# A change to a kernel

A Trainium2 kernel in raw Bass for eight cores. Each change is traced through the code before it is run; then its result is given, and at the end why.

## The inputs

From the reference program:

~~~python
D_MODEL = 1024
BATCH = 8
SEQ = 2048
DEPTH = 1
DEC_BATCH = 128
DEC_SEQ = 8
N_MEM = 256
D_A = 384
D_B = 384
N_XHEADS = 4
XHEAD_DIM = 64
D_X = N_XHEADS * XHEAD_DIM
D_MIX = D_A + D_B + D_X
CONV_A = 3
CONV_B = 31
SPLIT_SIZES = (D_A, D_A, D_A, D_A, D_B, D_B, D_B, D_X, D_X)
D_IN = 4 * D_A + 3 * D_B + 2 * D_X
EPS = 1e-6
def setup_inputs(seed: int = 0) -> dict:
    key = jax.random.key(seed)
    ks = jax.random.split(key, 24)
    f32 = jnp.float32
    nrm = lambda k, shape, s: jax.random.normal(k, shape, f32) * s
    return {
        "x_prompt": nrm(ks[0], (BATCH, SEQ, D_MODEL), 1.0),
        "x_sample": nrm(ks[1], (DEC_BATCH, DEC_SEQ, D_MODEL), 1.0),
        "state_conv_a": nrm(ks[2], (DEPTH, DEC_BATCH, CONV_A - 1, D_A), 1.0),
        "state_conv_b": nrm(ks[3], (DEPTH, DEC_BATCH, CONV_B - 1, D_B), 0.5),
        "cache_mem_k": nrm(ks[4], (DEPTH, DEC_BATCH, N_MEM, N_XHEADS, XHEAD_DIM), 1.0),
        "cache_mem_v": nrm(ks[5], (DEPTH, DEC_BATCH, N_MEM, N_XHEADS, XHEAD_DIM), 1.0),
        "mem_prompt": nrm(ks[6], (BATCH, N_MEM, D_MODEL), 1.0),
        "g_norm": 1.0 + nrm(ks[7], (DEPTH, D_MODEL), 0.02),
        "w_in": nrm(ks[8], (DEPTH, D_MODEL, D_IN), D_MODEL ** -0.5),
        "w_conv_a": nrm(ks[9], (DEPTH, CONV_A, D_A), CONV_A ** -0.5),
        "b_conv_a": nrm(ks[10], (DEPTH, D_A), 0.01),
        "w_conv_b": nrm(ks[11], (DEPTH, CONV_B, D_B), CONV_B ** -0.5),
        "b_conv_b": nrm(ks[12], (DEPTH, D_B), 0.01),
        "ln_g": 1.0 + nrm(ks[13], (DEPTH, D_B), 0.02),
        "ln_b": nrm(ks[14], (DEPTH, D_B), 0.01),
        "w_out": nrm(ks[15], (DEPTH, D_MIX, D_MODEL), D_MIX ** -0.5),
        "g_mem": 1.0 + nrm(ks[16], (DEPTH, D_MODEL), 0.02),
        "w_mem_k": nrm(ks[17], (DEPTH, D_MODEL, D_X), D_MODEL ** -0.5),
        "w_mem_v": nrm(ks[18], (DEPTH, D_MODEL, D_X), D_MODEL ** -0.5),
        "g_final": 1.0 + nrm(ks[19], (D_MODEL,), 0.02),
    }
~~~

## The kernel

This version passes the check below. Parts that the changes do not touch are left out, as marked.

~~~python
import numpy as np
import concourse.bass as bass
import concourse.mybir as mybir
from concourse.bass_utils import run_bass_kernel_spmd
from contextlib import ExitStack
F32 = mybir.dt.float32
BF16 = mybir.dt.bfloat16
AF = mybir.ActivationFunctionType
ALU = mybir.AluOpType
AXX = mybir.AxisListType.X
EPS = 1e-6
NCORES = 8
COL = {"bg": 0, "cg": 384, "v": 768, "za": 1152, "ab": 1536, "gb": 1920, "zb": 2304, "q": 2688, "zx": 2944}
CHUNKS = [(g, j) for j in range(3) for g in ("gb", "ab")] + [("q", 0), ("q", 1), ("zx", 0), ("zx", 1)]
CHUNKS += [("zb", j) for j in range(3)] + [(g, j) for j in range(3) for g in ("cg", "v", "za", "bg")]
CH = {c: i for i, c in enumerate(CHUNKS)}
MUL = {"ab": 0.5, "q": 0.125}
# ... lines 18 to 21 left out
PREP = [("p", 0, t) for t in range(4)] + [("s", 0, 0), ("m", 0, 0), ("m", 0, 1)]
PREP += [("p", b, t) for b in (1, 2, 3) for t in range(4)]
NP = {k: i for i, k in enumerate(PREP)}
S = "s"
OUT = [(b, t) for b in (0, 1, 2) for t in range(4)] + [(S, 0)] + [(3, t) for t in range(4)]
NO = {k: i for i, k in enumerate(OUT)}
NEXT = [PREP[7:11], PREP[11:15], PREP[15:19], []]
LAST_HALVES = (slice(0, 512), slice(512, 1024))
# ... lines 30 to 32 left out
S_BANKS = [("s_" + g, [(g, j) for j in range(3)]) for g in ("gb", "ab")] + [("s_qz", [("q", 0), ("q", 1), ("zx", 0), ("zx", 1)])]
S_BANKS += [("s_" + g, [(g, j) for j in range(3)]) for g in ("zb", "cg", "v", "za", "bg")]
ACT_S = ["tanh", "q", "zb", "cg", "za", "conv", "lnsilu"]
# ... lines 36 to 60 left out
    def wait_ge(self, sem, n):
        if n > self.seen.get(sem.name, 0):
            self.seen[sem.name] = n
            self.engine.wait_ge(sem, n)
def build_nc():
# ... lines 66 to 76 left out
    cols = din("cols", (128, C_END))
# ... lines 78 to 84 left out
    yp = dout("yp", (2048, 1024))
    ys = dout("ys", (128, 1024))
# ... lines 87 to 97 left out
    with ExitStack() as es:
# ... lines 99 to 102 left out
        win = T("win", (128, 25, 8, 128), BF16)
        wout = T("wout", (128, 8, 1024), BF16)
        hT = [T("hT%d" % i, (128, 8, 512), BF16) for i in range(2)]
# ... lines 106 to 159 left out
        ubuf_s = hT[1][:].rearrange("p a b -> p (a b)")[:, 0:3 * UW].rearrange("p (j w) -> p j w", w=UW)
# ... lines 161 to 174 left out
        v_xh, v_ht, v_resid, v_norm, v_win, v_mem = sem("x_scaled"), sem("h_copy"), sem("resid"), sem("y_norm"), sem("w_cast_dve"), sem("mem_v")
# ... lines 176 to 180 left out
        d_idf, d_gfin, d_cst, d_sca, d_scb, d_wout, d_zero = (sem("dma_" + n) for n in ("ident", "gfin", "cst", "sca", "scb", "wout", "zero"))
# ... lines 182 to 185 left out
        d_y = [sem("dma_y%d" % i) for i in range(4)]
# ... lines 187 to 194 left out
        def x_tile(k):
            n = NP[k]
# ... lines 197 to 203 left out
        def x_res(k):
            n = NO[k]
            return stg[:, n % 4, :], d_res[n % 4], 16 * (n // 4 + 1)
# ... lines 207 to 221 left out
        def bank_read(k):
            s = k[0]
            if s == "gb":
                return c_tanh, by3(*k[1:])
            if s == "ab":
# ... lines 227 to 231 left out
            if s == "zb":
# ... lines 233 to 253 left out
            if s == "out":
                return v_resid, 2 * NO[k[1:3]] + k[3] + 1
            if s == "ht":
                return v_ht, NP[k[1:]] + 1
# ... lines 258 to 269 left out
            return {"s_gb": (c_s, ACT_S["tanh"]), "s_ab": (v_s, DVE_S["glu32"]), "s_qz": (c_s, ACT_S["q"]), "s_zb": (c_s, ACT_S["zb"]),
                    "s_cg": (c_s, ACT_S["cg"]), "s_v": (v_s, DVE_S["cgv"]), "s_za": (c_s, ACT_S["za"]), "s_bg": (v_s, DVE_S["bg"]),
                    "s_conv": (c_s, ACT_S["conv"]), "s_lnst": (v_s, DVE_S["lnvar"]), "s_ln": (v_s, DVE_S["lnx"])}[s]
        def free_bank(on, *key):
            i = bank.add(*key)
            old = bank.before(*key)
            if old is not None:
                on.wait_ge(*bank_read(old))
            return pb[i]
        def bank_of(*key):
            return pb[bank.slot(*key)]
        def fills(i, *key):
            fill_at[key] = len(fill_at) + 1
            i.then_inc(filled, 1)
        def full(*key):
            return filled, fill_at[key]
        def u_out(e, on, b, j):
            if b == S:
# ... lines 288 to 292 left out
        def u_in(e, on, b):
            n = {0: 1, S: 1, 1: 2, 2: 3, 3: 4}[b]
            if b == S:
                on.wait_ge(*full("out", 0, 3, 1))
            elif b:
                on.wait_ge(*full("out", b - 1, 3, 1))
            if b == 1:
                on.wait_ge(*full("s_conv"))
                on.wait_ge(d_uw0[2], 16)
            for j in range(3):
                on.wait_ge((d_uw0 if b == 0 else d_uw)[j], 16 * n)
                for t in range(4):
                    q = slice(32 * t, 32 * t + 32)
                    if b == S:
                        src = uds[128 * j:128 * j + 128, t:t + 608].rearrange("(g c) w -> c g w", c=32)
                        e.dma_start(out=u4_s[q, j, :, 0:608], in_=src).then_inc(d_u4[j], 16)
                    else:
                        w = 540 - (t == 3)
                        src = ud[128 * j:128 * j + 128, 512 * b + t:512 * b + t + w].rearrange("(g c) w -> c g w", c=32)
                        e.dma_start(out=u4[q, j, :, 0:w], in_=src).then_inc((d_u4 if b else d_u40)[j], 16)
        def tensor_program(pe):
            on = Waits(pe)
            def transposes(kind, b, t):
                p = free_bank(on, "ht", kind, b, t)[:].bitcast(BF16).rearrange("p (k c) -> p k c", c=128)
                n = NP[kind, b, t]
                on.wait_ge(v_idb, 1)
                on.wait_ge(v_xh, n + 1)
# ... lines 320 to 336 stand in the diff
                if b == 0:
                    on.wait_ge(d_u40[j], 64)
                else:
                    on.wait_ge(d_u4[j], 64 * (b + 1))
                for m in range(8):
                    for i4 in range(4):
                        i = pe.matmul(p[32 * i4:32 * i4 + 32, :], lhsT=w4[:, (4 * j + i4) * 8 + m, :], rhs=u4[:, j, i4, 4 * m:4 * m + 512],
                                      start=(m == 0), stop=(m == 7))
                fills(i, "conv", b, j)
            def scores(b, t):
                banks = [free_bank(on, "sc", b, t, hp) for hp in range(2)]
                on.wait_ge(c_q, by2(b, 1))
                on.wait_ge(c_mem, 4)
                for jx in range(2):
                    for hp in range(2):
# ... lines 352 to 354 left out
                        if jx == 1:
                            fills(i, "sc", b, t, hp)
            def turn_p(b, t):
                p = free_bank(on, "pt", b, t)[:].bitcast(BF16).rearrange("p (h c) -> p h c", c=128)
# ... lines 359 to 361 left out
                fills(i, "pt", b, t)
            def weighted(b):
                on.wait_ge(v_pt, by4(b, 3))
                on.wait_ge(v_mem, 2)
                for jx in range(2):
                    p = free_bank(on, "o", b, jx)
# ... lines 368 to 372 left out
                    fills(i, "o", b, jx)
            def ln_stats(b):
                p = free_bank(on, "lnst", b)
# ... lines 376 to 384 left out
                fills(i, "lnst", b)
            def ln_spread(b):
                for key, col, s in (("lnr", 2, g_lnr), ("lnm", 3, v_lnnb)):
                    p = free_bank(on, key, b)
# ... lines 389 to 391 left out
                    fills(i, key, b)
            def out_proj(b, tiles):
                o = outT_s if b == S else outT
                for grp in (tiles,):
                    banks = {(t, half): free_bank(on, "out", b, t, half) for t in grp for half in range(2)}
                    on.wait_ge(d_wout, 16)
                    for ks in ((0, 1, 6, 7), (2, 3, 4, 5)):
                        for t in grp:
                            for half in range(2):
                                for k in ks:
                                    if b == S:
# ... lines 403 to 412 left out
                                if ks[0] == 2:
                                    fills(i, "out", b, t, half)
            def memory_kv():
                for mt in range(2):
                    p = free_bank(on, "mkv", mt)
                    for c in range(4):
                        on.wait_ge(*w_cast(NW["m", c]))
                    on.wait_ge(v_ht, NP["m", 0, 1] + 1)
                    for k in range(8):
                        i = pe.matmul(p[:], lhsT=mT[:, k, mt * 128:(mt + 1) * 128], rhs=wkv[:, :, k, :], start=(k == 0), stop=(k == 7))
                    fills(i, "mkv", mt)
                for jx in range(2):
                    p = free_bank(on, "mkt", jx)
                    for k in range(8):
                        i = pe.matmul(p[:, 0:256], lhsT=wkv[:, jx, k, :], rhs=mT[:, k, :], start=(k == 0), stop=(k == 7))
                    fills(i, "mkt", jx)
            def project_s(key, chunks):
                p = free_bank(on, key)
                on.wait_ge(v_ht, NP["s", 0, 0] + 1)
                for n, c in enumerate(chunks):
                    for k in range(8):
                        i = pe.matmul(p[:, n * 128:(n + 1) * 128], lhsT=win[:, CH[c], k, :], rhs=hT_s[:, k, :], start=(k == 0), stop=(k == 7))
                fills(i, key)
            def conv_s():
                p = free_bank(on, "s_conv")
# ... lines 438 to 443 left out
                fills(i, "s_conv")
            def ln_stats_s():
                p = free_bank(on, "s_lnst")
# ... lines 447 to 451 left out
                fills(i, "s_lnst")
            def ln_spread_s():
                p = free_bank(on, "s_ln")
                on.wait_ge(g_lnrs, 1)
                on.wait_ge(v_s, DVE_S["lnnb"])
                for n in range(2):
                    i = pe.transpose(out=p[:, n * 128:(n + 1) * 128], in_=lnt_s[:, 0, 2 + n:3 + n].to_broadcast([128, 128]), identity=idf[:])
                fills(i, "s_ln")
            def scores_s(g):
                p = free_bank(on, "s_sc", g)
# ... lines 462 to 467 left out
                fills(i, "s_sc", g)
            def turn_p_s(g):
                p = free_bank(on, "s_pt", g)[:].bitcast(BF16).rearrange("p (h c) -> p h c", c=128)
# ... lines 471 to 473 left out
                fills(i, "s_pt", g)
            def weighted_s(g):
                p = free_bank(on, "s_pv", g)
                on.wait_ge(v_pts, g + 1)
                on.wait_ge(d_kv[1], 16 * (g + 1))
                for mc in range(2):
                    for s in range(4):
                        i = pe.matmul(p[32 * s:32 * s + 32, 0:256], lhsT=pT_s[:, mc, 32 * s:32 * s + 32], rhs=skv[:, 1, s, mc * 256:(mc + 1) * 256],
                                      start=(mc == 0), stop=(mc == 1))
                fills(i, "s_pv", g)
            def heads_s(g):
                p = free_bank(on, "s_o", g)
                on.wait_ge(v_om, g + 1)
                for jx in range(2):
                    i = pe.matmul(p[:, jx * 32:(jx + 1) * 32], lhsT=om[:, jx * 128:(jx + 1) * 128], rhs=cst[:, C_SEL:C_SEL + 32], start=True, stop=True)
# ... lines 489 to 501 stand in the diff
                    heads_s(GROUP[b - 1] + 1)
                project(b, "gb", 2)
                project(b, "ab", 2)
                if b == 3:
                    out_proj(S, (0,))
                project(b, "q", 0)
                project(b, "q", 1)
                if b == 1:
# ... lines 510 to 523 stand in the diff
                    memory_kv()
                if g0 is not None:
# ... lines 526 to 533 stand in the diff
                turn_p(b, 0)
                scores(b, 2)
                if g0 is not None:
                    turn_p_s(g0)
                conv(b, 2)
                project(b, "v", 0)
                turn_p(b, 1)
                scores(b, 3)
                if nxt:
                    transposes(*nxt[0])
                project(b, "za", 0)
                if g0 is not None:
                    weighted_s(g0)
                turn_p(b, 2)
                project(b, "bg", 0)
                ln_stats(b)
                if g0 is not None:
                    heads_s(g0)
                project(b, "cg", 1)
# ... lines 553 to 555 left out
                project(b, "v", 1)
                weighted(b)
                project(b, "za", 1)
                project(b, "bg", 1)
# ... lines 560 to 564 left out
                project(b, "cg", 2)
                project(b, "v", 2)
                project(b, "za", 2)
                project(b, "bg", 2)
# ... lines 569 to 579 left out
        def scalar_program(act):
            on = Waits(act)
            E_ORDER = [(hp, jx) for hp in range(2) for jx in range(2)]
            def square_x(kind, b, t):
                k = (kind, b, t)
                n = NP[k]
                x, s, v = x_tile(k)
                on.wait_ge(s, v)
                if xh_before(n) is not None:
                    on.wait_ge(*full("ht", *PREP[xh_before(n)]))
                if n >= 8:
                    on.wait_ge(g_rsn, n - 7)
                act.activation(out=xh_of(n), in_=x, func=AF.Square, accum_out=ssn[:, n % 8:n % 8 + 1]).then_inc(c_ssq, 1)
            def cast_w(i):
                kind, c = WSEQ[i]
                on.wait_ge(*w_loaded(i))
                act.activation(out=win[:, c].rearrange("p k w -> p (k w)"), in_=stg[:, WSLOT[i], :], func=AF.Copy,
                               scale=MUL.get(CHUNKS[c][0], 1.0)).then_inc(c_win, 1)
            def tanh(b, j):
# ... lines 599 to 604 left out
                on.wait_ge(*full("gb", b, j))
                act.activation(out=th[j % 2][:], in_=bank_of("gb", b, j)[:], func=AF.Tanh, scale=0.5).then_inc(c_tanh, 1)
            def copy_q(b, j):
# ... lines 608 to 610 left out
                act.activation(out=qT[:, j, :], in_=bank_of("q", b, j)[:], func=AF.Copy).then_inc(c_q, 1)
            def gate_x(b, j):
# ... lines 613 to 615 left out
                act.activation(out=szx[j][:], in_=bank_of("zx", b, j)[:], func=AF.Silu).then_inc(c_zx, 1)
            def gate_b(b, j):
# ... lines 618 to 621 left out
                on.wait_ge(*full("zb", b, j))
                act.activation(out=szb[j], in_=bank_of("zb", b, j)[:], func=AF.Silu).then_inc(c_zb, 1)
            def copy_cg(b, j):
# ... lines 625 to 630 left out
                act.activation(out=th[j % 2][:], in_=bank_of("cg", b, j)[:], func=AF.Copy).then_inc(c_cg, 1)
            def gate_a(b, j):
# ... lines 633 to 641 left out
                act.activation(out=sza[j % 2][:], in_=bank_of("za", b, j)[:], func=AF.Silu).then_inc(c_za, 1)
            def exps(b, t):
# ... lines 644 to 651 left out
                for hp, jx in E_ORDER:
                    h = 2 * jx + hp
                    on.wait_ge(v_max, 2 * by4(b, t) - 1 + hp)
                    act.activation(out=p_t[:, t % 2, h * 256:(h + 1) * 256], in_=bank_of("sc", b, t, hp)[:, jx * 256:(jx + 1) * 256],
                                   func=AF.Exp, bias=nmx[:, t, hp, jx:jx + 1], accum_out=lsum[:, t, hp, jx:jx + 1]).then_inc(c_exp, 1)
            def conv_out(b, j):
                p = bank_of("conv", b, j)
# ... lines 659 to 664 left out
                if j == 2 and b:
                    on.wait_ge(c_sq2, NO[b - 1, 3] + 1)
# ... lines 667 to 673 left out
            def out_square(b, t):
                n = NO[b, t]
# ... lines 676 to 680 left out
                if b != S:
                    on.wait_ge(*full("lnst", b))
                act.activation(out=yq[2], in_=x_res((b, t))[0], func=AF.Square, accum_out=ss2[:, n % 4:n % 4 + 1]).then_inc(c_sq2, 1)
            def memory_out():
                for mt in range(2):
                    on.wait_ge(*full("mkv", mt))
                    act.activation(out=sza[mt][:], in_=bank_of("mkv", mt)[:], func=AF.Copy).then_inc(c_mem, 1)
                for jx in range(2):
                    on.wait_ge(*full("mkt", jx))
                    act.activation(out=KT[:, jx, :], in_=bank_of("mkt", jx)[:, 0:256], func=AF.Copy).then_inc(c_mem, 1)
                for mt in range(2):
                    on.wait_ge(c_mem, mt + 1)
                    rows = slice(mt * 128, mt * 128 + 128)
                    act.dma_start(out=o_pk[rows, :], in_=sza[mt][:, 0:256]).then_inc(d_pkv[mt], 16)
                    act.dma_start(out=o_pv[rows, :], in_=sza[mt][:, 256:512]).then_inc(d_pkv[mt], 16)
            def front_s():
                on.wait_ge(v_glu, by3(0, 2))
                on.wait_ge(*full("s_gb"))
                act.activation(out=th[0][:, 0:384], in_=bank_of("s_gb")[:, 0:384], func=AF.Tanh, scale=0.5).then_inc(c_s, 1)
                on.wait_ge(*full("s_qz"))
                act.activation(out=szx_s[:], in_=bank_of("s_qz")[:, 256:512].rearrange("p (j w) -> p j w", w=128), func=AF.Silu)
                on.wait_ge(g_set, 5)
                for jx in range(2):
                    for hp in range(2):
                        h, po = 2 * jx + hp, 64 * hp
                        i = act.activation(out=qbd[po:po + 64, jx, :, 8 * h:8 * h + 8],
                                           in_=seqs(bank_of("s_qz")[po:po + 64, jx * 128:(jx + 1) * 128], 8), func=AF.Copy)
                i.then_inc(c_s, 1)
            def gates_s():
                on.wait_ge(*full("o", 0, 1))
                on.wait_ge(*full("s_zb"))
                act.activation(out=szb_s, in_=bank_of("s_zb")[:, 0:384].rearrange("p (j w) -> p j w", w=128), func=AF.Silu).then_inc(c_s, 1)
                on.wait_ge(v_cgv, by3(0, 2))
                on.wait_ge(*full("s_cg"))
                act.activation(out=th[1][:, 0:384], in_=bank_of("s_cg")[:, 0:384], func=AF.Copy).then_inc(c_s, 1)
                on.wait_ge(v_outa, by3(0, 2))
                on.wait_ge(*full("s_za"))
                act.activation(out=sza[0][:, 0:384], in_=bank_of("s_za")[:, 0:384], func=AF.Silu).then_inc(c_s, 1)
            def conv_out_s():
                on.wait_ge(*full("o", 0, 1))
                on.wait_ge(*full("s_conv"))
                for j in range(3):
                    p = bank_of("s_conv")[:, j * 128:(j + 1) * 128]
# ... lines 724 to 726 left out
            def ln_silu_s():
                on.wait_ge(v_s, DVE_S["lnx"])
                for j in range(3):
                    i = act.activation(out=yy_s[:, j, :], in_=yy_s[:, j, :], func=AF.Silu, scale=cst[:, C_LNG + j:C_LNG + j + 1],
                                       bias=cst[:, C_LNB + j:C_LNB + j + 1])
                i.then_inc(c_s, 1)
            def exps_s(g):
# ... lines 734 to 737 left out
                act.activation(out=p_s[:], in_=bank_of("s_sc", g)[:, 0:256], func=AF.Exp, bias=nmx_s[:, g:g + 1],
                               accum_out=lsum_s[:, g:g + 1]).then_inc(c_exps, 1)
            act.dma_start(out=idf[:], in_=ident_d[:, :]).then_inc(d_idf, 16)
            act.dma_start(out=cst[:], in_=cols[:, :]).then_inc(d_cst, 16)
# ... lines 742 to 744 left out
            for t in range(4):
                square_x("p", 0, t)
            on.wait_ge(d_cst, 16)
            for i in range(4):
                cast_w(i)
            for b in range(4):
                g0 = GROUP.get(b)
                nxt = NEXT[b]
                for j in range(3):
                    tanh(b, j)
                    if b == 0 and j < 2:
                        cast_w(4 + j)
                if b == 3:
                    out_square(S, 0)
                if b:
                    for k in nxt[:2]:
# ... lines 761 to 775 stand in the diff
                    square_x(*nxt[1])
                if g0 is not None:
                    exps_s(g0)
                for t in range(3):
                    exps(b, t)
# ... lines 781 to 788 stand in the diff
                gate_a(b, 0)
                copy_cg(b, 1)
                if nxt:
                    square_x(*nxt[3])
                gate_a(b, 1)
                if g0 is not None:
                    exps_s(g0 + 1)
                copy_cg(b, 2)
                ln_silu(b, 0)
                gate_a(b, 2)
                ln_silu(b, 1)
                ln_silu(b, 2)
                if b == 0:
                    gates_s()
                for t in range(4):
                    out_square(b, t)
        def vector_program(dve):
# ... lines 806 to 811 left out
            def scale_x(kind, b, t):
                k = (kind, b, t)
                n = NP[k]
                on.wait_ge(g_rsn, n + 1)
                dve.tensor_scalar(out=xh_of(n), in0=x_tile(k)[0], scalar1=rsn[:, n % 8:n % 8 + 1], scalar2=None,
                                  op0=ALU.mult).then_inc(v_xh, 1)
            def copy_h(kind, b, t):
                k = (kind, b, t)
                src = bank_of("ht", *k)[:].bitcast(BF16).rearrange("p (k c) -> p k c", c=128)
                on.wait_ge(d_cst, 16)
                on.wait_ge(*full("ht", *k))
                if kind == "m":
                    dve.tensor_copy(out=mT[:, :, t * 128:(t + 1) * 128], in_=src).then_inc(v_ht, 1)
                    return
                if kind == "s":
                    dst = hT_s[:]
                else:
                    dst = hT[b % 2][:, :, t * 128:(t + 1) * 128]
# ... lines 830 to 834 left out
                dve.tensor_tensor(out=dst, in0=src, in1=cst[:, C_GN:C_GN + 8].unsqueeze(2).to_broadcast([128, 8, 128]), op=ALU.mult).then_inc(v_ht, 1)
            def cast_w(i):
                kind, c = WSEQ[i]
                on.wait_ge(*w_loaded(i))
                if kind == "w":
                    j = dve.tensor_scalar(out=win[:, c].rearrange("p k w -> p (k w)"), in0=stg[:, WSLOT[i], :], scalar1=MUL.get(CHUNKS[c][0], 1.0), scalar2=None, op0=ALU.mult)
                else:
                    j = dve.tensor_tensor(out=wkv[:, c], in0=stg[:, WSLOT[i], :].rearrange("p (k w) -> p k w", k=8),
                                          in1=cst[:, C_GM:C_GM + 8].unsqueeze(2).to_broadcast([128, 8, 128]), op=ALU.mult)
                j.then_inc(v_win, 1)
            def glu(b, j):
# ... lines 846 to 850 left out
                on.wait_ge(*full("ab", b, j))
                p = bank_of("ab", b, j)
# ... lines 853 to 857 left out
            def score_max(b, t):
                if b:
                    on.wait_ge(c_exp, 4 * by4(b - 1, t))
                for hp in range(2):
                    on.wait_ge(*full("sc", b, t, hp))
                    dve.tensor_reduce(out=nmx[:, t, hp, :], in_=bank_of("sc", b, t, hp)[:].rearrange("p (a m) -> p a m", m=256), axis=AXX,
# ... lines 864 to 872 left out
            def turned_p(b, t):
                if b == 0:
                    on.wait_ge(*w_cast(16))
                    on.wait_ge(*w_cast(11))
                else:
                    on.wait_ge(*full("o", b - 1, 1))
                if b == 1:
                    on.wait_ge(v_s, DVE_S["outb"])
                on.wait_ge(*full("pt", b, t))
                src = bank_of("pt", b, t)[:].bitcast(BF16).rearrange("p (h c) -> p h c", c=128)
                dve.tensor_copy(out=pT[:, :, t * 128:(t + 1) * 128], in_=src).then_inc(v_pt, 1)
# ... lines 884 to 886 left out
            def conv_a_in(b, j):
# ... lines 888 to 893 left out
                n = step(dve.tensor_tensor(out=bv[:, 2:514], in0=th[j % 2][:], in1=bank_of("v", b, j)[:], op=ALU.mult))
                on.wait_ge(v_self, n)
                dve.tensor_copy(out=cvh[:, j, :], in_=bv[:, 512:514]).then_inc(v_cgv, 1)
            def conv_a(b, j):
# ... lines 898 to 909 left out
                dve.tensor_tensor(out=z[:], in0=z[:], in1=bank_of("bg", b, j)[:], op=ALU.mult).then_inc(v_bgz, 1)
# ... lines 911 to 925 left out
            def ln_elem(b):
                pr, pm = bank_of("lnr", b), bank_of("lnm", b)
# ... lines 928 to 939 left out
            def attn_out(b, jx):
# ... lines 941 to 943 left out
                dve.tensor_tensor(out=outT[:, 6 + jx, :], in0=szx[jx][:], in1=bank_of("o", b, jx)[:], op=ALU.mult).then_inc(v_outx, 1)
            def out_norm(b, t):
                n = NO[b, t]
                x = x_res((b, t))[0]
                on.wait_ge(d_gfin, 16)
                on.wait_ge(g_rs2, n + 1)
                for h in LAST_HALVES if (b, t) == (3, 3) else (slice(0, 1024),):
                    dve.scalar_tensor_tensor(out=x[:, h], in0=x[:, h], scalar=rs2[:, n % 4:n % 4 + 1], in1=gfin[:, h], op0=ALU.mult,
                                             op1=ALU.mult).then_inc(v_norm, 1)
            def out_resid(b, t):
                x, s, v = x_res((b, t))
                on.wait_ge(s, v)
                for half in range(2):
                    on.wait_ge(*full("out", b, t, half))
                    h = slice(half * 512, half * 512 + 512)
                    dve.tensor_tensor(out=x[:, h], in0=x[:, h], in1=bank_of("out", b, t, half)[:], op=ALU.add).then_inc(v_resid, 1)
            def glu_s():
# ... lines 961 to 963 left out
                t, p = th[0][:, 0:384], bank_of("s_ab")[:, 0:384]
                for j in range(3):
                    h = slice(j * 128, j * 128 + 128)
# ... lines 967 to 970 left out
            def conv_a_s():
# ... lines 972 to 978 left out
                n = step(dve.tensor_tensor(out=cb_s[:, :, :, 2:10], in0=r4(th[1][:, 0:384]), in1=r4(bank_of("s_v")[:, 0:384]), op=ALU.mult))
# ... lines 980 to 993 left out
                dve.tensor_tensor(out=z, in0=z, in1=bank_of("s_bg")[:, 0:384], op=ALU.mult).then_inc(v_s, 1)
# ... lines 995 to 1000 left out
            def ln_elem_s():
                p = bank_of("s_ln")
                on.wait_ge(*full("s_ln"))
                n = step(dve.tensor_tensor(out=yy_s, in0=yy_s, in1=p[:, 0:128].unsqueeze(1).to_broadcast([128, 3, 128]), op=ALU.mult))
                on.wait_ge(v_self, n)
                dve.tensor_tensor(out=yy_s, in0=yy_s, in1=p[:, 128:256].unsqueeze(1).to_broadcast([128, 3, 128]), op=ALU.add).then_inc(v_s, 1)
            def out_b_s():
                on.wait_ge(c_s, ACT_S["lnsilu"])
                dve.tensor_tensor(out=outT_s[:, 3:6, :], in0=yy_s, in1=szb_s, op=ALU.mult).then_inc(v_s, 1)
            def score_max_s(g):
                on.wait_ge(*full("s_sc", g))
                dve.tensor_reduce(out=nmx_s[:, g:g + 1], in_=bank_of("s_sc", g)[:, 0:256], axis=AXX, op=ALU.max, negate=True).then_inc(v_maxs, 1)
# ... lines 1013 to 1017 left out
            def turned_p_s(g):
# ... lines 1019 to 1021 left out
                dve.tensor_copy(out=pT_s[:], in_=bank_of("s_pt", g)[:].bitcast(BF16).rearrange("p (h c) -> p h c", c=128)[:, 0:2, :]).then_inc(v_pts, 1)
            def mask_o_s(g):
# ... lines 1024 to 1026 left out
                dve.tensor_tensor(out=om[:].rearrange("p (h d) -> p h d", d=64), in0=bank_of("s_pv", g)[:, 0:256].rearrange("p (h d) -> p h d", d=64),
                                  in1=cst[:, C_MASK:C_MASK + 4].unsqueeze(2).to_broadcast([128, 4, 64]), op=ALU.mult).then_inc(v_om, 1)
            def attn_out_s(g):
                on.wait_ge(*full("s_o", g))
                dve.tensor_tensor(out=outT_s[:, 6:8, 32 * g:32 * g + 32], in0=szx_s[:, :, 32 * g:32 * g + 32],
                                  in1=bank_of("s_o", g)[:, 0:64].rearrange("p (j w) -> p j w", w=32), op=ALU.mult).then_inc(v_outxs, 1)
            dve.memset(cvh[:], 0.0)
            on.wait_ge(d_idf, 16)
            dve.tensor_copy(out=idb[:], in_=idf[:]).then_inc(v_idb, 1)
            for t in range(4):
                scale_x("p", 0, t)
                if t:
                    copy_h("p", 0, t - 1)
            copy_h("p", 0, 3)
            cast_w(6)
            for b in range(4):
                g0 = GROUP.get(b)
                nxt = NEXT[b]
                for j in range(3):
                    glu(b, j)
                    if b == 0:
                        cast_w(7 + j)
                    if j == 1 and b - 1 in GROUP:
                        attn_out_s(GROUP[b - 1] + 1)
                if b == 3:
                    out_resid(S, 0)
# ... lines 1053 to 1068 stand in the diff
                    for mt in range(2):
                        on.wait_ge(*full("mkv", mt))
                        on.wait_ge(c_mem, mt + 1)
                        dve.tensor_copy(out=V[:, mt, :], in_=bank_of("mkv", mt)[:, 256:512]).then_inc(v_mem, 1)
                else:
                    for k in nxt[:2]:
                        scale_x(*k)
                if b == 1:
                    y_bf16_s()
                    on.wait_ge(*full("s_lnst"))
# ... lines 1079 to 1097 stand in the diff
                score_max(b, 2)
                turned_p(b, 0)
                norm_p(b, 1)
                if g0 is not None:
                    turned_p_s(g0)
                y_bf16(b, 1)
                conv_a_in(b, 0)
                score_max(b, 3)
                turned_p(b, 1)
                norm_p(b, 2)
                if nxt:
                    copy_h(*nxt[0])
                y_bf16(b, 2)
                if g0 is not None:
                    mask_o_s(g0)
                turned_p(b, 2)
                norm_p(b, 3)
                conv_a(b, 0)
                on.wait_ge(*full("lnst", b))
# ... lines 1117 to 1127 stand in the diff
                    copy_h(*nxt[1])
                    scale_x(*nxt[3])
                for jx in range(2):
                    attn_out(b, jx)
                conv_a_in(b, 1)
                conv_a(b, 1)
                if g0 is not None:
                    score_max_s(g0 + 1)
                ln_elem(b)
                if nxt:
                    copy_h(*nxt[2])
                if g0 is not None:
                    norm_p_s(g0 + 1)
                out_b(b, 0)
                conv_a_in(b, 2)
                conv_a(b, 2)
# ... lines 1144 to 1158 left out
        def pool_program(pool):
            on = Waits(pool)
            own = [0]
            def rsqrt(dst, src, mul, n_src, done):
                pool.tensor_scalar(out=dst, in0=src, scalar1=mul, scalar2=EPS, op0=ALU.mult, op1=ALU.add).then_inc(g_self, 1)
                own[0] += 1
                on.wait_ge(g_self, own[0])
                pool.tensor_tensor(out=dst, in0=dst, in1=nhalf[:, 0:n_src], op=ALU.pow).then_inc(done, 1)
            def rsqrt_x(kind, b, t):
                n = NP[kind, b, t]
                on.wait_ge(c_ssq, n + 1)
                if n >= 8:
                    on.wait_ge(v_xh, n - 7)
                rsqrt(rsn[:, n % 8:n % 8 + 1], ssn[:, n % 8:n % 8 + 1], 1.0 / 1024, 1, g_rsn)
            def taps(j):
                on.wait_ge(d_cst, 16)
                on.wait_ge(g_w4, j)
                c = slice(C_WC4 + 32 * j, C_WC4 + 32 * j + 32)
                pool.tensor_tensor(out=w4[:, 32 * j:32 * j + 32, :], in0=cst[:, C_E4:C_E4 + 32].unsqueeze(1).to_broadcast([128, 32, 32]),
                                   in1=cst[:, c].unsqueeze(2).to_broadcast([128, 32, 32]), op=ALU.mult).then_inc(g_w4, 1)
            def load_wa(i):
                c = slice(13 + 4 * i, 17 + 4 * i)
                pool.dma_start(out=win[:, c].rearrange("p c k w -> p c (k w)"), in_=w_in[:, c, :], max_dma_last_dim=4096).then_inc(d_wa[i], 16)
            def load_kv(g, part):
# ... lines 1183 to 1204 stand in the diff
            on.wait_ge(g_set, 3)
            pool.memset(u4[96:128, :, :, 539:540], 0.0).then_inc(g_set, 1)
            on.wait_ge(g_set, 4)
            pool.memset(qbd[:], 0.0).then_inc(g_set, 1)
            on.wait_ge(g_set, 5)
            pool.dma_start(out=ud_v[:, :, 0:30], in_=zt[:, :, 0:30]).then_inc(d_zero, 16)
            for t in range(4):
                rsqrt_x("p", 0, t)
            on.wait_ge(d_zero, 16)
            for b in range(4):
                g0 = GROUP.get(b)
                nxt = NEXT[b]
                if b == 0:
                    for j in range(3):
# ... lines 1219 to 1227 stand in the diff
                    pool.dma_start(out=wout[:], in_=w_out[:, :, :], max_dma_last_dim=4096).then_inc(d_wout, 16)
                if b == 3:
                    out_round(S)
                    pool.dma_start(out=o_sb_old[:, :, :], in_=scb_rows[:, 8:30, :]).then_inc(d_small[4], 16)
                for k in nxt[:2]:
                    rsqrt_x(*k)
                if b == 1:
                    on.wait_ge(v_s, DVE_S["lnvar"])
                    rsqrt(lnt_s[:, :, 2], lnt_s[:, :, 1], 1.0, 1, g_lnrs)
                if g0 is not None:
                    on.wait_ge(*full("s_sc", g0))
                    load_kv(g0 + 1, 0)
                if nxt:
                    rsqrt_x(*nxt[2])
                if g0 is not None:
# ... lines 1243 to 1259 left out
        def sync_program(sp):
            on = Waits(sp)
            def load_x(kind, b, t):
                k = (kind, b, t)
                n = NP[k]
                x, s, v = x_tile(k)
                if n >= 4:
                    on.wait_ge(v_xh, x_before(n) + 1)
                src = {"p": xp, "m": mem, "s": xs}[kind]
                r = b * 512 + t * 128
                sp.dma_start(out=x, in_=src[r:r + 128, :]).then_inc(s, 16)
            def load_w(i):
                kind, c = WSEQ[i]
                if w_before(i) is not None:
                    on.wait_ge(*w_cast(w_before(i)))
                sp.dma_start(out=stg[:, WSLOT[i], :], in_=(w_in if kind == "w" else w_mem)[:, c, :]).then_inc(d_w[WSLOT[i]], 16)
            def load_res(b, t):
                n = NO[b, t]
                x, s, v = x_res((b, t))
                if n < 4:
                    on.wait_ge(*w_cast(12 + n))
                else:
# ... lines 1282 to 1295 stand in the diff
                load_x(*k)
            for j in range(3):
                u_out(sp, on, S, j)
            on.wait_ge(v_s, DVE_S["glu32"])
# ... lines 1300 to 1305 stand in the diff
                for k in NEXT[b][2:]:
                    load_x(*k)
                if b == 0:
# ... lines 1309 to 1319 stand in the diff
                    u_in(sp, on, S)
            on.wait_ge(v_glu, by3(3, 2))
            sp.dma_start(out=o_pb[:, :, :], in_=u32[:]).then_inc(d_small[1], 16)
            on.wait_ge(v_cgv, by3(3, 2))
            sp.dma_start(out=o_pa[:, :, :], in_=cvh[:]).then_inc(d_small[2], 16)
            for t in range(4):
                n = NO[3, t]
                for i, h in enumerate(LAST_HALVES if t == 3 else (slice(0, 1024),)):
                    on.wait_ge(v_norm, n + 1 + i)
                    sp.dma_start(out=yp[1536 + 128 * t:1664 + 128 * t, h], in_=x_res((3, t))[0][:, h]).then_inc(d_yl[t + i], 16)
            for sl in range(4):
                sp.wait_ge(d_y[sl], 16 * sum(1 for o in OUT if NO[o] % 4 == sl and o[0] != 3))
            for i in range(5):
                sp.wait_ge(d_yl[i], 16)
            for i in range(5):
                sp.wait_ge(d_small[i], 16)
            for i in range(2):
                sp.wait_ge(d_pkv[i], 32)
# ... lines 1338 to 1360 left out
def kernel(x_prompt, x_sample, state_conv_a, state_conv_b, cache_mem_k, cache_mem_v, mem_prompt,
# ... lines 1362 to 1370 left out
    cols = np.zeros((128, C_END), np.float32)
    cols[:, C_GN:C_GN + 8] = f(g_norm)[0].reshape(8, 128).T
    cols[:, C_GM:C_GM + 8] = f(g_mem)[0].reshape(8, 128).T
    for c, a in ((C_BCB, b_conv_b), (C_LNG, ln_g), (C_LNB, ln_b), (C_BCA, b_conv_a)):
        cols[:, c:c + 3] = f(a)[0].reshape(3, 128).T
    cols[:, C_WCA:C_WCA + 9] = f(w_conv_a)[0].reshape(3, 3, 128).transpose(2, 1, 0).reshape(128, 9)
    taps = np.zeros((32, 384), np.float32)
    taps[0:31] = f(w_conv_b)[0]
    cols[:, C_WC4:C_WC4 + 96] = taps.reshape(8, 4, 12, 32).transpose(1, 3, 2, 0).reshape(128, 96)
    row = np.arange(128)
    cols[row, C_E4 + row % 32] = 1.0
    cols[row, C_SEL + 8 * (row // 32) + row % 8] = 1.0
    cols[row, C_MASK + row // 8 % 4] = 1.0
    order = [(COL[g] + 128 * j) // 128 for g, j in CHUNKS]
    w_mem = np.concatenate([f(w_mem_k)[0], f(w_mem_v)[0]], axis=1)
    shared = dict(
        w_in=chunked(f(w_in)[0], order), w_mem=chunked(w_mem, [0, 1, 2, 3]),
        w_out=np.ascontiguousarray(f(w_out)[0].reshape(8, 128, 1024).transpose(1, 0, 2)),
        cols=cols, g_final=f(g_final), ident=np.eye(128, dtype=np.float32),
# ... lines 1390 to 1410 left out
    y_prompt = np.stack([R[c]["yp"] for c in range(NCORES)], 0)
    y_sample = np.concatenate([R[c]["ys"].reshape(16, 8, 1024) for c in range(NCORES)], 0)
# ... lines 1413 to 1420 left out
~~~

## The check

Each version is built for the chip and then run in the instruction-level simulator with its race detector on. The run must end, and the outputs must be finite and agree with the reference within bounds. A version can fail by a data race, a semaphore race, a deadlock, NaN or inf, wrong values, a read of memory that it has not written, or a refusal by the build. The simulator fills memory that was never written with NaN and refuses most reads of bytes that still belong to an earlier tile. The race detector takes semaphore waits and drains, with what follows from them, as order. Queue order serves between TensorE's matmuls and transposes, except in the row-tile case below; on another engine it does not order a compute instruction's write after an earlier compute instruction's read, whatever the distance. It also counts as data races, when nothing orders them, two engines on one PSUM bank and 32-partition quadrant, reads included; two matmuls from different row tiles of one tiling mode into one bank and quadrant; and two Pool instructions in which different Q7 cores both read or both write the same 16 partitions, the cores being counted from each operand's start partition. A wait on an engine's compute instruction covers its earlier compute instructions. Most reads of SBUF or PSUM bytes last written under another tensor's name are refused, padding included.

## Change 1, to the kernel above

~~~diff
--- before.py
+++ after.py
@@ -320,17 +320,18 @@
                 for k in range(8):
                     i = pe.transpose(out=p[:, k, :], in_=xh_of(n)[:, k * 128:(k + 1) * 128], identity=idb[:])
                 fills(i, "ht", kind, b, t)
-            def project(b, g, j):
-                p = free_bank(on, g, b, j)
+            def project(b, g, j, cols=slice(0, 512)):
+                p = free_bank(on, g, b, j) if cols.start == 0 else bank_of(g, b, j)
                 c = CH[g, j]
-                on.wait_ge(v_ht, NP["p", b, 3] + 1)
+                on.wait_ge(v_ht, NP["p", b, cols.stop // 128 - 1] + 1)
                 if c < 13:
                     on.wait_ge(*w_cast(NW["w", c]))
                 else:
                     on.wait_ge(d_wa[(c - 13) // 4], 16)
                 for k in range(8):
-                    i = pe.matmul(p[:], lhsT=win[:, c, k, :], rhs=hT[b % 2][:, k, :], start=(k == 0), stop=(k == 7))
-                fills(i, g, b, j)
+                    i = pe.matmul(p[:, cols], lhsT=win[:, c, k, :], rhs=hT[b % 2][:, k, cols], start=(k == 0), stop=(k == 7))
+                if cols.stop == 512:
+                    fills(i, g, b, j)
             def conv(b, j):
                 p = free_bank(on, "conv", b, j)
                 on.wait_ge(g_w4, j + 1)
@@ -489,13 +490,19 @@
                 fills(i, "s_o", g)
             for t in range(4):
                 transposes("p", 0, t)
-            on.wait_ge(d_idf, 16)
-            on.wait_ge(d_cst, 16)
             for b in range(4):
                 g0 = GROUP.get(b)
                 nxt = NEXT[b]
-                project(b, "gb", 0)
-                project(b, "ab", 0)
+                if b == 0:
+                    project(b, "gb", 0, slice(0, 256))
+                    project(b, "ab", 0, slice(0, 256))
+                    on.wait_ge(d_idf, 16)
+                    on.wait_ge(d_cst, 16)
+                    project(b, "gb", 0, slice(256, 512))
+                    project(b, "ab", 0, slice(256, 512))
+                else:
+                    project(b, "gb", 0)
+                    project(b, "ab", 0)
                 project(b, "gb", 1)
                 project(b, "ab", 1)
                 if b - 1 in GROUP:
@@ -510,14 +517,18 @@
                     conv_s()
                 project(b, "zx", 0)
                 project(b, "zx", 1)
-                project(b, "zb", 0)
+                if b == 0:
+                    transposes("s", 0, 0)
                 if b == 1:
                     ln_stats_s()
+                project(b, "zb", 0)
+                if b == 0:
+                    transposes("m", 0, 0)
                 project(b, "zb", 1)
+                if b == 1:
+                    ln_spread_s()
                 project(b, "zb", 2)
                 if b == 0:
-                    transposes("s", 0, 0)
-                    transposes("m", 0, 0)
                     transposes("m", 0, 1)
                     for key, chunks in S_BANKS[:3]:
                         project_s(key, chunks)
@@ -526,8 +537,6 @@
                     scores_s(g0)
                 scores(b, 0)
                 conv(b, 0)
-                if b == 1:
-                    ln_spread_s()
                 scores(b, 1)
                 conv(b, 1)
                 project(b, "cg", 0)
@@ -761,15 +770,18 @@
                         square_x(*k)
                 copy_q(b, 0)
                 copy_q(b, 1)
+                if b == 0:
+                    for k in PREP[4:7]:
+                        square_x(*k)
                 if b == 1:
                     conv_out_s()
                 gate_x(b, 0)
                 gate_x(b, 1)
                 for j in range(3):
                     gate_b(b, j)
-                if b == 0:
-                    for k in PREP[4:7]:
-                        square_x(*k)
+                if b == 1:
+                    ln_silu_s()
+                if b == 0:
                     front_s()
                     square_x(*nxt[0])
                     memory_out()
@@ -781,8 +793,6 @@
                     conv_out(b, t)
                     if t == 1:
                         copy_cg(b, 0)
-                    if b == 1 and t == 0:
-                        ln_silu_s()
                 exps(b, 3)
                 if nxt:
                     square_x(*nxt[2])
@@ -1053,16 +1063,16 @@
                     out_norm(S, 0)
                 if b == 0:
                     cast_w(10)
+                    scale_x("s", 0, 0)
                     cast_w(11)
+                    scale_x("m", 0, 0)
                     cast_w(12)
-                    scale_x("s", 0, 0)
-                    scale_x("m", 0, 0)
                     copy_h("s", 0, 0)
                     scale_x("m", 0, 1)
+                    cast_w(13)
                     copy_h("m", 0, 0)
-                    cast_w(13)
+                    cast_w(14)
                     copy_h("m", 0, 1)
-                    cast_w(14)
                     glu_s()
                     cast_w(15)
                     cast_w(16)
@@ -1079,19 +1089,18 @@
                     ln_var(lnt_s, v_s, bank_of("s_lnst")[:, 0:2].rearrange("p (t w) -> p t w", w=2))
                     on.wait_ge(g_lnrs, 1)
                     ln_nb(lnt_s, v_s)
+                    ln_elem_s()
                 if g0 is not None:
                     score_max_s(g0)
                 score_max(b, 0)
                 if b == 0:
                     scale_x(*nxt[0])
                 if b == 1:
-                    ln_elem_s()
+                    out_b_s()
                 score_max(b, 1)
                 if g0 is not None:
                     norm_p_s(g0)
                 norm_p(b, 0)
-                if b == 1:
-                    out_b_s()
                 y_bf16(b, 0)
                 if b == 0:
                     scale_x(*nxt[1])
@@ -1117,11 +1126,11 @@
                 if b:
                     on.wait_ge(*full("lnm", b - 1))
                 ln_var(lnt, v_lnvar, bank_of("lnst", b)[:, 0:8].rearrange("p (t w) -> p t w", w=2))
+                turned_p(b, 3)
                 if g0 is not None:
                     attn_out_s(g0)
                 if nxt:
                     scale_x(*nxt[2])
-                turned_p(b, 3)
                 on.wait_ge(g_lnr, b + 1)
                 ln_nb(lnt, v_lnnb)
                 if nxt:
@@ -1183,22 +1192,12 @@
                 src = (ck, cv)[part]
                 pool.dma_start(out=skv[:, part, :, :], in_=src[:, 4 * g:4 * g + 4, :], max_dma_last_dim=4096).then_inc(d_kv[part], 16)
             def out_round(b):
-                nt = 1 if b == S else 4
-                def store(t):
-                    n = NO[b, t]
-                    on.wait_ge(v_norm, n + 1)
-                    dst = ys[:, :] if b == S else yp[b * 512 + t * 128:b * 512 + (t + 1) * 128, :]
-                    pool.dma_start(out=dst, in_=x_res((b, t))[0]).then_inc(d_y[n % 4], 16)
-                for t in range(nt):
+                for t in range(1 if b == S else 4):
                     n = NO[b, t]
                     on.wait_ge(c_sq2, n + 1)
                     if n >= 4:
                         on.wait_ge(v_norm, n - 3)
                     rsqrt(rs2[:, n % 4:n % 4 + 1], ss2[:, n % 4:n % 4 + 1], 1.0 / 1024, 1, g_rs2)
-                    if t and b != 3:
-                        store(t - 1)
-                if b != 3:
-                    store(nt - 1)
             pool.memset(nhalf[:], -0.5).then_inc(g_set, 1)
             pool.memset(ones[:], 1.0).then_inc(g_set, 1)
             pool.memset(zt[:], 0.0).then_inc(g_set, 1)
@@ -1219,9 +1218,9 @@
                         u_out(pool, on, 0, j)
                         taps(j)
                     pool.dma_start(out=ubuf_s, in_=scb[:, :, :], max_dma_last_dim=4096).then_inc(d_scb, 16)
+                    u_in(pool, on, 0)
                     for k in PREP[4:7]:
                         rsqrt_x(*k)
-                    u_in(pool, on, 0)
                     on.wait_ge(*w_loaded(13))
                     for i in range(3):
                         load_wa(i)
@@ -1282,14 +1281,19 @@
                     on.wait_ge(d_y[n % 4], 16 * (n // 4))
                 src = xs[:, :] if b == S else xp[b * 512 + t * 128:b * 512 + (t + 1) * 128, :]
                 sp.dma_start(out=x, in_=src).then_inc(s, 16)
+            def store_y(b, t):
+                n = NO[b, t]
+                on.wait_ge(v_norm, n + 1)
+                dst = ys[:, :] if b == S else yp[b * 512 + t * 128:b * 512 + (t + 1) * 128, :]
+                sp.dma_start(out=dst, in_=x_res((b, t))[0]).then_inc(d_y[n % 4], 16)
             for t in range(4):
                 load_x("p", 0, t)
-            for i in range(13):
+            for i in range(8):
                 load_w(i)
             load_x("s", 0, 0)
             load_x("m", 0, 0)
             load_x("m", 0, 1)
-            for i in range(13, 17):
+            for i in range(8, 17):
                 load_w(i)
             sp.dma_start(out=cvh_s[:], in_=sca[:, :, :]).then_inc(d_sca, 16)
             for k in NEXT[0][:2]:
@@ -1300,6 +1304,10 @@
             sp.dma_start(out=o_sb_new[:, :, :], in_=us32).then_inc(d_small[3], 16)
             for b in range(4):
                 if b:
+                    for t in range(4):
+                        store_y(b - 1, t)
+                    if b == 3:
+                        load_res(S, 0)
                     for j in range(3):
                         u_out(sp, on, b, j)
                     u_in(sp, on, b)
@@ -1309,11 +1317,11 @@
                     on.wait_ge(d_wout, 16)
                     sp.dma_start(out=gfin[:], in_=g_final.partition_broadcast(128)).then_inc(d_gfin, 16)
                 for t in range(4):
+                    if (b, t) == (3, 3):
+                        store_y(S, 0)
                     load_res(b, t)
                 for k in NEXT[b + 1][:2] if b < 3 else []:
                     load_x(*k)
-                if b == 2:
-                    load_res(S, 0)
                 if b == 0:
                     on.wait_ge(v_s, DVE_S["cgv"])
                     sp.dma_start(out=o_sa[:, :, :], in_=cvh_s[:]).then_inc(d_small[0], 16)
~~~

### Trace

1. The diff, in order.
- `project` gains `cols`; at b=0, gb0 and ab0 are done in two 256-column halves. The `d_idf` and `d_cst` waits move between the halves.
- PE: `transposes("s")` and `("m",0)` move up among the zb projections. `ln_stats_s` goes before zb0 and `ln_spread_s` after zb1.
- ACT: squares of s, m0, m1 move before `gate_x`; `ln_silu_s` moves before the exps.
- DVE: scales and casts are interleaved; `ln_elem_s` and `out_b_s` come earlier; `turned_p(b,3)` moves before `attn_out_s` and `scale_x(nxt[2])`.
- Pool: output stores are removed; `u_in(0)` goes before `rsqrt_x` of s and m.
- SP: `store_y` is added; x loads follow `load_w(7)`; `load_res(S)` moves into b=3.

2. Split projection, data. For `slice(0,256)`, `cols.stop // 128 - 1` = 1, so the wait is `v_ht` ≥ 2. `copy_h("p",0,0)` and `(0,1)` give 1 and 2 in DVE order, and they write hT[0] columns 0:256, exactly what is read. The second half waits for 4. Other calls use stop 512, so index 3, the old wait.

3. Split projection, PSUM. Does `start=(k == 0)` of the second half ruin the first? By the Trainium skill's PSUM page, the first matmul's flag clears written bits over the whole 2 KiB bank, not data. The order is gb 0:256 (k=0..7 complete), ab 0:256 in another bank, then gb 256:512. The first half receives no further accumulation, so its finished sums stay.

4. Split projection, counting. `free_bank` runs only for `cols.start == 0`; the second half uses `bank_of`, so there is one bank entry. `fills` runs only at stop 512, gb0 before ab0, so one count each. Tanh waits `full("gb",0,0)`, after both halves, so ACT never shares the bank with PE.

5. The moved `d_idf`/`d_cst` waits. The first halves read only win and hT. The transposes read idb under `v_idb`. Both waits still precede every use of idf and cst on PE.

6. Block 0: is there a cycle among the moved s/m work? The s scale (n=4) needs `g_rsn` ≥ 5, from Pool after `u_in(0)`. That needs `d_uw0[0..2]`, hence u_out of block 0 and the glus. `glu(0,2)` precedes `cast_w(10)` and `scale_x("s")` on DVE. ACT's `c_ssq` 5 follows only `copy_q`. PE reaches `transposes("s")` after zx1, and no s/m result is needed before that.

7. Continue on DVE: cast 10, scale s, cast 11, scale m0, cast 12, copy s, scale m1, cast 13, copy m0, cast 14, copy m1. Copy m0 needs PE past zb0; copy m1 needs PE past zb2. Could a zb weight be cast after these copies? Formerly all zb projections preceded `transposes("s")`, while `copy_h("s")` preceded cast 13, so zb weights are at casts up to 12. Those precede copy m0. `v_xh` and `v_ht` still count s, m0, m1 as 5, 6, 7.

8. PSUM banks there, taking eight rotating (the allocator is not printed): ht s follows gb1, zb0 ab1, ht m0 gb2, zb1 ab2, zb2 q0, ht m1 q1. Their readers are tanh, glu and `copy_q`, all ahead of the moved squares on ACT. s_gb and s_ab follow zx0 and zx1; `gate_x` waits only for PE work already done.

9. SP loads. `load_x` of s, m0, m1 waits `v_xh` at `x_before(n)+1`. If that needed an s or m scale, `load_w(8)` behind it would starve the DVE's `cast_w(8)`. Four p tiles load with no wait, and `if n >= 4` fits waits for scales of p tiles only, free of casts. `x_before` itself is left out. `load_w(8)` and later keep their own `w_before` waits.

10. Block 1 sample LN. DVE: `y_bf16_s`, wait s_lnst, `ln_var`, wait `g_lnrs`, `ln_nb`, then `ln_elem_s` waits `full("s_ln")`. PE: s_conv, zx, `ln_stats_s`, zb0, zb1, `ln_spread_s`, zb2. ACT: `conv_out_s` precedes `gate_x`; `gate_b(1,2)` waits zb2, which waits for lnnb, which needs only `conv_out_s`. `ln_silu_s` then waits lnx, and `out_b_s` waits lnsilu. Each arrow points forward. Pool's `g_lnrs` depends on lnvar alone, after the next squares. ACT_S order keeps conv then lnsilu, and v_s order keeps lnvar, lnnb, lnx, outb.

11. In-place writes of yy_s: `ln_elem_s` runs after s_lnst was filled, so the read by `y_bf16_s`, which PE's statistics wait for, is done. `ln_silu_s` waits lnx, and `out_b_s` waits lnsilu. `turned_p` at b=1 still waits outb.

12. `turned_p(b,3)` before `scale_x(nxt[2])`: does PE need that scale or `attn_out_s` before pt(b,3)? PE order is ln_stats, heads_s, cg1, then lines left out, then v1 and `weighted(b)`, which needs all four pT tiles. Three lines are left out. The s_o bank was filled only two fills before, so its reader is not needed yet under rotation. `norm_p(b,3)` is earlier on DVE. No printed line makes a cycle.

13. Stores on SP. `store_y(b-1,t)` waits `v_norm` n+1; block b-1's residual loads and the `NEXT[b][:2]` loads were issued an SP iteration earlier. The out_norm calls for p blocks are in left-out lines. `load_res(1,0)` (n=4) waits d_y[0] 16, after `store_y(0,0)` was issued. `load_res(S,0)` (n=12, slot 0) waits 48: stores n=0, 4, 8, the last issued just above it at b=3. Left at b=2 it would have waited on its own queue; it was moved.

14. `load_res(3,0..2)`, n=13..15, wait 48 on slots 1..3, all issued. n=16 waits d_y[0] 64; `store_y(S,0)` stands just before it at `(b, t) == (3, 3)`. That store waits `v_norm` 13, from `out_norm(S,0)`, which needs `load_res(S)`, `out_proj(S)`, ACT's `out_square(S)` and Pool's `out_round(S)`, none dependent on the later SP lines. The final totals are 64, 48, 48, 48, matching the closing wait.

15. Waits removed with Pool's stores: `v_norm` n+1. rs2 reuse is still closed by `on.wait_ge(v_norm, n - 3)`. ss2 reuse: ACT's out_square follows the residual add, which follows the reload, which follows the store, which waits `v_norm`, which follows `g_rs2`; the chain now runs through SP. lnt column 2 in Pool is ordered by DVE's `full("lnm", b - 1)` wait before `ln_var`.

16. No certain fault is found. The riskiest new access is the second-half start in a bank already holding half a result, closed by the first half's finished k loop and the single `fills`. Next is the SP store/load chain, closed by `store_y(S, 0)` before `load_res(3,3)`. What remains is in left-out bank and slot tables. The forecast is a pass.

Verdict before the run: it passes the check (chance of passing: 83 in 100).

### Result

The version passed the check.

## Why change 1 passed

A near version deadlocked:

~~~text
DeadlockException: Deadlock detected!
simulate(): machine quiescent with 5 timeline(s) still parked — deadlock:
  Core 0: SP waits for an instruction of its own.
  Core 0: SP is stuck at I-4707 (EventSemaphore, just before kernel.py:1283): dma_y0 (Sem175) is 32 and must be >= 48. SP I-4710 (DMACopy, kernel.py:1288) would add 16, but comes 3 instructions after this wait, on the same engine; 1 more instruction would add to it.
  Core 0: PE is stuck at I-2404 (EventSemaphore, just before kernel.py:332): resid (Sem128) is 24 and must be >= 25. DVE I-4108 (TensorTensor, kernel.py:969) would add 1, but comes 2 instructions after I-4106, where DVE is stuck; 9 more instructions would add to it.
[cut]
~~~

From that version to this one:

~~~diff
--- before.py
+++ after.py
@@ -1307,4 +1307,6 @@
                     for t in range(4):
                         store_y(b - 1, t)
+                    if b == 3:
+                        load_res(S, 0)
                     for j in range(3):
                         u_out(sp, on, b, j)
@@ -1319,6 +1321,4 @@
                         store_y(S, 0)
                     load_res(b, t)
-                    if (b, t) == (2, 3):
-                        load_res(S, 0)
                 for k in NEXT[b + 1][:2] if b < 3 else []:
                     load_x(*k)
~~~

The easiest place to break was SP's residual chain. Stores moved from Pool to SP, so a load's wait and the store that feeds it now sit on one in-order queue. `load_res(S, 0)` has n=12 and slot 0, so `on.wait_ge(d_y[n % 4], 16 * (n // 4))` asks for 48: the stores for n=0, 4 and 8. The n=8 store is `store_y(2, 0)`, issued at the top of b=3. The passing version puts `load_res(S, 0)` under `if b == 3:` just after those stores.

The near version kept it at `(b, t) == (2, 3)`, ahead of that store. The message shows it: `dma_y0` is 32 and must be 48, and I-4710 on the same engine, 3 instructions later, would add 16. The pending `resid` wait for 25 is 2*12+0+1, the sample block's first half, which likewise needs that load.

In the kernel before the change Pool issued the stores, so SP could wait at b=2. For n=16 the wait is 64, met by `store_y(S, 0)` placed just before `load_res(3, 3)`. The rule comes from the code and the message: a queue cannot pass its own wait to reach the instruction that satisfies it. How the near version behaves on a chip was not run.

The trace in hindsight. The forecast was right. Step 13 decided it and named the near version's fault; step 14's 64 and 48 totals recount correctly.

Step 6, "follows only `copy_q`": the tanhs, `cast_w(4)` and `cast_w(5)` also precede those squares on ACT. Step 8, "all ahead of the moved squares on ACT": `glu`, reader of the ab banks, runs on DVE. Step 10, "needs only `conv_out_s`": lnnb also needs `y_bf16_s`, s_lnst, `g_lnrs` and the earlier `scale_x` of `nxt[:2]`.

Steps 7, 8, 9 and 12 rested on left-out tables or lines: weight order, eight rotating banks, `x_before`, the PE lines before v1. The pass settles those doubts for this simulator run.

To carry over. When stores move onto the queue that also issues the buffer-reuse loads, list that queue in order and check for each reuse wait that every store it counts is issued earlier on it.
